# A change to a kernel

A Trainium2 kernel in raw Bass. Each change is traced through the code before it is run; then its result is given, and at the end why.

## The inputs

From the reference program:

~~~python
D_MODEL = 1024
BATCH = 1
SEQ = 512
DEPTH = 2
N_GROUPS = 4
GROUP_WIDTH = D_MODEL // N_GROUPS
D_MIX = N_GROUPS * GROUP_WIDTH
HEAD_DIM = 64
CHUNK = 64
EPS = 1e-6
MASK_VALUE = -1e30
MIN_POS = 1e-30
HA = GROUP_WIDTH // HEAD_DIM
DK_A = HEAD_DIM
DV_A = HEAD_DIM
HB = GROUP_WIDTH // HEAD_DIM
DK_B = HEAD_DIM // 2
DV_B = HEAD_DIM
GLA_GATE_RANK = 16
GLA_GATE_NORMALIZER = 16.0
HC = GROUP_WIDTH // HEAD_DIM
MLA_Q_RANK = 256
MLA_KV_RANK = 128
MLA_NOPE = 64
MLA_ROPE = 32
MLA_V = HEAD_DIM
ROPE_THETA = 10000.0
Q_BLOCK = 128
HD = GROUP_WIDTH // HEAD_DIM
DK_D = HEAD_DIM
DV_D = HEAD_DIM
GDN_CONV = 4
D_FF = 2816
FFN_CONV = 3
IN_SPLITS = (
    HA * DK_A, HA * DK_A, HA * DV_A, HA * DV_A,
    HB * DK_B, HB * DK_B, HB * DV_B, GLA_GATE_RANK, HB * DV_B,
    MLA_Q_RANK, MLA_KV_RANK, MLA_ROPE,
    HD * DK_D, HD * DK_D, HD * DV_D, HD, HD, HD * DV_D,
)
D_IN = sum(IN_SPLITS)
N_A_LAYERS = DEPTH // 2
N_B_LAYERS = DEPTH - N_A_LAYERS
MAIN_W = (3 * D_MODEL) // 4
def setup_inputs(seed=0):
    out = dict(first_inputs(seed))
    for name, value in second_inputs(seed + 1).items():
        if name != "x":
            out[name + "_2"] = value
    return out
def setup_inputs(seed=0):
    import zlib
    import numpy as np
    out = dict(_drawn_inputs(seed))
    spreads = {}
    factors = {'mla_q_norm_g': 2.733,
     'mem_2': 2.969,
     'a_norm_2': 8.0,
     'a_q_norm_2': 8.0,
     'a_k_norm_2': 8.0,
     'a_lambda_q1_2': 8.0,
     'a_lambda_k1_2': 6.183,
     'a_lambda_k2_2': 5.481,
     'a_subln_2': 8.0,
     'kv_norm_2': 8.0,
     'b_norm_2': 8.0,
     'mem_norm_2': 8.0,
     'mem_w_kv_2': 2.918,
     'mem_q_norm_2': 8.0,
     'mem_k_norm_2': 8.0}
    for name, (base, spread) in spreads.items():
        noise = np.random.default_rng([zlib.crc32(name.encode()), seed]).standard_normal(out[name].shape)
        drawn = base * np.exp(spread * noise) if base else spread * noise
        out[name] = jnp.asarray(drawn.astype(out[name].dtype))
    for name, factor in factors.items():
        out[name] = (out[name] * factor).astype(out[name].dtype)
    return out
~~~

## The kernel

This version passes the check below. Parts that the changes do not touch are left out, as marked.

~~~python
import numpy as np
import concourse.bass as bass
from concourse import mybir
from contextlib import ExitStack
F32 = mybir.dt.float32
F32R = mybir.dt.float32r
BF16 = mybir.dt.bfloat16
ACT = mybir.ActivationFunctionType
ALU = mybir.AluOpType
AX = mybir.AxisListType
P = 128
S = 512
# ... lines 13 to 28 left out
class Plan:
    def __init__(self):
        self.blocks = []
        self.units = []
        self.first = {}
    def unit(self, name, source, nk, pieces, rows=P, width=1):
        start = len(self.blocks)
        for k in range(nk):
            for w in range(width):
                mine = [(max(o - w * P, 0), c + max(w * P - o, 0), min(o + n, (w + 1) * P) - max(o, w * P))
                        for o, c, n in pieces if o < (w + 1) * P and o + n > w * P]
                self.blocks.append((source, k * P, rows, mine))
# ... lines 41 to 48 left out
    def slots(self):
        return -(-len(self.blocks) // SLOT_BLOCKS)
# ... lines 51 to 55 left out
def out_part(p, name, tiles):
    for i in range(KD):
        start = len(p.blocks)
        for k in tiles:
            p.blocks.append(("w_out", k * P, P, cols(P * i)))
        p.first[f"{name}{i}"] = len(p.units)
        p.units.append((f"{name}{i}", start, len(tiles)))
def layer_plan():
# ... lines 64 to 83 left out
    for h in range(4):
        p.unit(f"uq{h}", "mla_w_uq", 2, cols(96 * h, 96))
    for h in range(4):
        p.unit(f"uk{h}", "mla_w_ukv", 1, cols(128 * h, 64))
    while len(p.blocks) % 2:
        p.blocks.append(None)
# ... lines 90 to 128 left out
def laid_out(plan, sources):
    out = np.zeros((plan.slots, P, SLOT_BLOCKS * P), np.float32)
    for b, block in enumerate(plan.blocks):
# ... lines 132 to 253 left out
        self.eng, self.sem, self.count = eng, sem, {}
    def __call__(self, ins, sem=None):
        sem = sem or self.sem
# ... lines 257 to 269 left out
    def __call__(self, ins, sem=None):
        sem = sem or self.order.sem
# ... lines 272 to 311 left out
class Chip:
    SIGNALS = ("vec_step act_step pool_step dense_ready dense_used t_ready t_used v_ready v_used o_ready o_used  "
# ... lines 314 to 330 left out
        self.ring = sb("ring", RING * SLOT_BLOCKS * P)
# ... lines 332 to 368 left out
    def start(self):
        self.dense = Banks(self.psum[0:2], self.sem("dense_ready"), self.sem("dense_used"))
# ... lines 371 to 375 left out
    def sem(self, name):
        return self.flags[name]
# ... lines 378 to 385 left out
class Stream:
    def __init__(self, chip, plan, slot_of):
        self.chip, self.plan, self.slot_of = chip, plan, slot_of
        self.free_after = {i + RING: plan.last_unit_of(i) for i in range(plan.slots - RING)}
# ... lines 390 to 392 left out
    def load(self, sp, i):
        at = i % RING * SLOT_BLOCKS * P
        sp.dma_start(self.chip.ring[:, at:at + SLOT_BLOCKS * P], self.slot_of(i)).then_inc(self.chip.w_loaded[i % RING], 16)
    def first_loads(self, sp):
        for i in range(RING):
            self.load(sp, i)
        for b in range(RING):
            sp.wait_ge(self.chip.w_loaded[b], 16)
    def next_loads(self, sp, split):
        for b in range(RING):
            last = max(i for i in range(self.plan.slots) if i % RING == b)
            sp.wait_ge(self.chip.sem("lo_ready"), split.last_chunk(last) + 1)
            at = b * SLOT_BLOCKS * P
            sp.dma_start(self.chip.ring[:, at:at + SLOT_BLOCKS * P], self.slot_of(self.plan.slots + b)).then_inc(
                self.chip.w_loaded[b], 16)
# ... lines 408 to 414 stand in the diff
                    sp.wait_ge(self.chip.sem("lo_ready"), split.last_chunk(i - RING) + 1)
# ... lines 416 to 422 stand in the diff
        if i >= RING:
            pe.wait_ge(self.chip.w_loaded[i % RING], 16 * (i // RING))
    def units(self, *names):
        return self.plan.first[names[0]], self.plan.first[names[-1]] + 1
SPLIT_BLOCKS = 4
class Split:
    def __init__(self, chip, stream, u0, u1, tiles, before=0):
        self.chip, self.stream, self.tiles, self.before = chip, stream, tiles, before
        units = stream.plan.units
        b, end = units[u0][1], units[u1 - 1][1] + units[u1 - 1][2]
        self.chunks, self.chunk_of = [], {}
        while b < end:
            n = min(SPLIT_BLOCKS, end - b, SLOT_BLOCKS - b % SLOT_BLOCKS)
            for i in range(n):
                self.chunk_of[b + i] = (len(self.chunks), i)
# ... lines 438 to 440 left out
        for b, n in self.chunks:
            last = max(u for u in range(u0, u1) if units[u][1] < b + n)
            if units[last][1] + units[last][2] == b + n:
                self.used.append((last, "dense_ready", before + last - u0 + 1))
# ... lines 445 to 454 left out
    def scalar(self, act, u):
        self.scalar_chunks(act, len(list(self.until(0, u))))
# ... lines 457 to 492 left out
def split_product_steps(chip, pe, split, u, rhs, each=None):
    _, b0, nk = split.stream.plan.units[u]
    bank = chip.dense.fill(pe)
    for k in range(nk):
# ... lines 497 to 506 left out
        else:
            ins.then_inc(chip.sem("dense_ready"), 1)
# ... lines 509 to 512 left out
def product_steps(chip, pe, stream, u, rhs, m=P, each=None):
    _, b0, nk = stream.plan.units[u]
    bank = chip.dense.fill(pe)
    for k in range(nk):
# ... lines 517 to 522 left out
        if k == nk - 1:
            ins.then_inc(chip.sem("dense_ready"), 1)
# ... lines 525 to 528 left out
def dense_evac(chip, act, ops):
    bank = chip.dense.take(act)
    for i, (func, scale, dst, rows) in enumerate(ops):
        ins = act.activation(dst, bank[rows, :], func, scale=scale)
        if i == len(ops) - 1:
            ins.then_inc(chip.sem("dense_used"), 1)
class Meanwhile:
    def __init__(self, chip, stream, u0, u1, evac, rhs):
        self.chip, self.stream, self.u0, self.u1, self.evac, self.rhs = chip, stream, u0, u1, evac, rhs
# ... lines 538 to 545 left out
    def tensor(self, pe, n=99, blocks=None):
        self.walk = self.walk or self.steps(pe)
        if blocks:
            for _ in range(blocks):
                next(self.walk, None)
            return
        goal = min(self.made + n, self.u1)
        while self.made < goal:
            if next(self.walk, None) is None:
                return
    def scalar(self, act, n=99):
        for u in range(self.emptied, min(self.emptied + n, self.u1)):
            dense_evac(self.chip, act, self.evac[u - self.u0])
            self.emptied = u + 1
# ... lines 560 to 566 left out
def norm_sum(chip, pe, i, sq, width=S):
# ... lines 568 to 572 left out
def norm_rstd(chip, act, order, n, r, count=KD, size=D, width=S):
# ... lines 574 to 576 left out
def rstd(chip, act, order, dst, bank, size, done, bias="eps"):
# ... lines 578 to 585 left out
def input_stage(chip, stream, l, small_dram):
    nc = chip.nc
    chip.start()
    u0, u1 = stream.units("misc", "dz1")
# ... lines 590 to 595 left out
    split = Split(chip, stream, u0 + 1, u1, pairs_of(chip.t_r, DZS + 2 + KD, 4), before=1)
    with nc.Block() as block:
        @block.sync
        def _(sp):
            sp.dma_start(chip.small[:, 0:SMALL_COLS], small_dram).then_inc(chip.sem("small_in"), 16)
            stream.loads(sp, u0, u1, split)
# ... lines 602 to 618 left out
        def _(vec):
# ... lines 620 to 628 left out
            for i in range(1, len(evac)):
                split.vector(vec, u0 + i)
                if 0 <= i - 2 < 6:
                    n = i - 2
                    w = lambda j: chip.s("conv_d", 4 * n + j)
                    vec.wait_ge(chip.sem("dense_used"), i)
# ... lines 635 to 653 left out
def delta_stage(chip, stream):
    nc = chip.nc
    chip.start()
    u0, u1 = stream.units("ai0", "ag1")
# ... lines 658 to 666 left out
    meanwhile = Meanwhile(chip, stream, u0, u1, evac, chip.h)
# ... lines 668 to 677 left out
    U, W, WT, PT, R, STATE, VN = NT, N16T, N16, C32, N8, N4T, N4
# ... lines 679 to 688 left out
    of = lambda ap, e: spread(ap[:, 8 * e:8 * e + 8], CH)
    pair_view = lambda t0: chip.arena[:, t0 * S:(t0 + 2) * S]
    col = lambda x: slice(x * CH, (x + 1) * CH)
    half = lambda e: slice(64 * e, 64 * e + 64)
# ... lines 693 to 697 left out
    ring = Ring(chip.psum[2:8], chip.sem("t_ready"), [chip.sem(f"emptied{i}") for i in range(6)])
    at = {}
    with nc.Block() as block:
        @block.sync
        def _(sp):
            stream.loads(sp, u0, u1)
        @block.tensor
        def _(pe):
# ... lines 706 to 718 left out
            def product(name, e, lhsT, rhs):
                bank = fill(f"{name}{e}")
                for x in range(8):
                    for zz in range(2):
                        r = rhs[half(zz), half(zz)] if rhs is IDENT else rhs[e][half(zz), col(x)]
                        ins = pe.matmul(bank[half(zz), col(x)], lhsT[e][half(zz), col(x)], r, start=True, stop=True)
                made(ins)
            def gram(names, left, right):
                banks = [fill(n) for n in names]
                for t in range(TT):
                    for h in range(2):
                        for zz in range(2):
                            c = 2 * t + zz
                            for e in range(2):
                                ins = pe.matmul(banks[e][half(zz), col(2 * t + h)], left[h][half(e), col(c)], right[h][half(e), col(c)],
# ... lines 734 to 736 left out
            def crossed(names, left, right):
                banks = [fill(n) for n in names]
                for x in range(8):
                    for e in range(2):
                        for zz in range(2):
                            ins = pe.matmul(banks[zz][half(e), col(x)], left[e][half(zz), col(x)], right[e][half(zz), col(x)],
# ... lines 743 to 754 left out
            meanwhile.tensor(pe, blocks=3)
            for i in (0, 1):
                made(pe.matmul(fill(f"norm{i}"), chip.c("blk64"), sq[i], start=True, stop=True))
            meanwhile.tensor(pe, blocks=2)
# ... lines 759 to 778 left out
            meanwhile.tensor(pe, blocks=2)
            pe.wait_ge(chip.sem("kn_ready"), 4)
            gram(("gq0", "gq1"), k, q)
            meanwhile.tensor(pe, blocks=3)
            for e in range(2):
                pe.wait_ge(chip.sem("nt_ready"), e + 1)
                product("n", e, NT, IDENT)
                meanwhile.tensor(pe, blocks=2)
            for e in range(2):
# ... lines 788 to 791 left out
                meanwhile.tensor(pe, blocks=1)
            for e in range(2):
# ... lines 794 to 798 left out
                meanwhile.tensor(pe, blocks=1)
            for e in range(2):
# ... lines 801 to 803 left out
                meanwhile.tensor(pe, blocks=2)
            for e in range(2):
                after(f"n8_{e}", f"b{e}")
                product("c", e, N8, XT)
                meanwhile.tensor(pe, blocks=2)
            for e in range(2):
# ... lines 810 to 812 left out
                meanwhile.tensor(pe, blocks=1)
            for e in range(2):
                after(f"mid{e}", f"x16_{e}")
                product("d", e, X16, MID)
                meanwhile.tensor(pe, blocks=2)
            low = lambda zz: slice(64 * zz, 64 * zz + 32)
            high = lambda zz: slice(64 * zz + 32, 64 * zz + 64)
            for e in range(2):
# ... lines 821 to 834 left out
                meanwhile.tensor(pe, blocks=1)
            for e in range(2):
# ... lines 837 to 843 left out
                meanwhile.tensor(pe, blocks=1)
# ... lines 845 to 852 left out
            meanwhile.tensor(pe, blocks=1)
# ... lines 854 to 858 left out
            for c in range(1, NCH - 1):
                t, zz = c // 2, c % 2
                meanwhile.tensor(pe, blocks=1)
# ... lines 862 to 865 left out
                for h in range(2):
                    for e in range(2):
                        ins = pe.matmul(bank[half(e), col(h)], PT[zz][half(e), col(2 * t + h)], STATE[zz][half(e), col(2 * t + h)],
# ... lines 869 to 873 left out
            for x in range(8):
                t, h = x // 2, x % 2
                for zz in range(2):
                    for e in range(2):
                        ins = pe.matmul(outs[zz][half(e), col(x)], STATE[zz][half(e), col(x)], QE[h][half(e), col(2 * t + zz)],
# ... lines 879 to 883 left out
            for x in range(8):
                for zz in range(2):
                    for e in range(2):
                        ins = pe.matmul(banks[e][half(zz), col(x)], WT[zz][half(e), col(x)], STATE[zz][half(e), col(x)],
# ... lines 888 to 890 left out
            meanwhile.tensor(pe, blocks=2)
            after("ws0", "ws1")
            for x in range(8):
                for e in range(2):
                    for zz in range(2):
                        ins = pe.matmul(outs[zz][half(e), col(x)], VN[e][half(zz), col(x)], AT[e][half(zz), col(x)],
# ... lines 897 to 899 left out
            meanwhile.tensor(pe, blocks=4)
# ... lines 901 to 905 left out
        def _(act):
# ... lines 907 to 945 left out
            for e in range(2):
                empty(f"n8_{e}", N8[e])
            meanwhile.scalar(act, 1)
            for e in range(2):
                empty(f"x16_{e}", X16[e])
            meanwhile.scalar(act, 1)
            for e in range(2):
                empty(f"corner{e}", MID[e][:, 0:256], view=lambda bank: bank[:, 0:256])
            for e in range(2):
                empty(f"u{e}", U[e])
            empty("wt0", WT[0])
            for zz in range(2):
                empty(f"r{zz}", R[zz])
            meanwhile.scalar(act, 1)
            for zz in range(2):
# ... lines 961 to 970 stand in the diff
            tt, stt, ts = vec.tensor_tensor, vec.scalar_tensor_tensor, vec.tensor_scalar
            free = Chain(v)
            def take(name):
                return ring.full(vec, at[name]), ring.free(at[name])
            def copied(name, dst):
                bank, done = take(name)
                vec.tensor_copy(dst, bank).then_inc(done, 1)
            def added(name, dst):
                bank, done = take(name)
                tt(dst, dst, bank, ALU.add).then_inc(done, 1)
            ring.emptied(vec, at["gates"])
            v(tt(by_head(y), BA[:, 1], per_head(chip.s("dt", 0, 4)), ALU.add))
            v(stt(na, y, -1.0, y, ALU.mult, ALU.min))
            v(vec.tensor_copy(by_head(beta), BA[:, 0]), chip.sem("soft_ready"))
            vec.wait_ge(chip.sem("y_ready"), 1)
# ... lines 986 to 1099 left out
def gla_stage(chip, stream, group, names, evac, work):
    nc = chip.nc
    chip.start()
    u0, u1 = stream.units(*names)
    hgrn = group < 2
    nh, dk = (2, 64) if hgrn else (4, 32)
    nj = nh // 2
    n = work
    if hgrn:
# ... lines 1109 to 1124 left out
    SQ, OG, R = ([chip.t(n + nj * i + j) for j in range(nj)] for i in range(3))
# ... lines 1126 to 1136 left out
    meanwhile = Meanwhile(chip, stream, u0 if hgrn else u0 + 1, u1, evac, chip.h if hgrn else lambda k: chip.o((0, 1, 6, 7)[k]))
# ... lines 1138 to 1141 left out
    with nc.Block() as block:
        @block.sync
        def _(sp):
            stream.loads(sp, u0, u1)
        @block.tensor
        def _(pe):
            if not hgrn:
                product(chip, pe, stream, u0, lambda k: chip.t(MISC)[0:16, :])
            for j in range(nj):
                bank = chip.T.fill(pe)
                for t in range(TT):
                    ins = pe.transpose(bank[:, t * P:(t + 1) * P], vT[j][:, t * P:(t + 1) * P], chip.c("ident"))
                ins.then_inc(chip.sem("t_ready"), 1)
            def gram(bank, slot, x, y, j):
                for t in range(TT):
                    for h in range(2):
                        rows = slice((2 * j + h) * dk, (2 * j + h + 1) * dk)
                        for c in (2 * t, 2 * t + 1):
                            ins = pe.matmul(bank[parity(c), h, 256 * slot + t * CH:256 * slot + (t + 1) * CH],
                                            x[rows, chunk(c)], y[rows, chunk(c)], start=True, stop=True)
                return ins
            def diagonal(j):
                gram(chip.G.fill(pe), 0, k, q, j).then_inc(chip.sem("v_ready"), 1)
            def levels(j, pair):
                bank = chip.G.fill(pe)
# ... lines 1167 to 1174 stand in the diff
                            for z in range(2):
                                c = 4 * quad + 2 * i + z
                                at = (c // 2) * P
                                ins = pe.matmul(banks[z][:, 256 * i:256 * (i + 1)], part[parity(c), at:at + P],
                                                chip.decay_r[parity(c), 256 * half:256 * (half + 1)],
# ... lines 1180 to 1188 stand in the diff
                ins = pe.transpose(bank[:, t * P:(t + 1) * P], F1[:, t * P:(t + 1) * P], chip.c("ident"))
# ... lines 1190 to 1204 stand in the diff
            banks = [chip.T.fill(pe), chip.T.fill(pe)]
            for t in range(TT):
                for h in range(nh):
                    for c in (2 * t + 1, 2 * t):
                        if c < NCH - 1:
                            ins = pe.matmul(banks[1 - c % 2][h * dk:(h + 1) * dk, t * CH:(t + 1) * CH],
                                            KD_TOK[parity(c), t * P + h * dk:t * P + (h + 1) * dk], V_TOK[parity(c), t, h, :],
                                            start=True, stop=True)
                        if h == nh - 1 and c == NCH - 3:
# ... lines 1214 to 1220 stand in the diff
            pe.wait_ge(chip.sem("xl_ready"), 6)
            levels(0, LATE[2:4])
            for j in range(1, nj):
                diagonal(j)
                for pair in (EARLY, LATE[0:2], LATE[2:4]):
# ... lines 1226 to 1232 stand in the diff
                for c in range(NCH):
                    for h in (2 * j, 2 * j + 1):
# ... lines 1235 to 1241 stand in the diff
                        v = slice(64 * (h % 2), 64 * (h % 2) + 64)
                        for c in (2 * t, 2 * t + 1):
                            ins = pe.matmul(bank[v, c % 2, t * CH:(t + 1) * CH], V_TOK[parity(c), t, h, :],
# ... lines 1245 to 1254 stand in the diff
            act.preload_act_table_set(EXP_LN)
            if hgrn:
                act.wait_ge(chip.sem("f_ready"), 2)
                act.activation(F1, F1, ACT.Ln).then_inc(chip.sem("ln_ready"), 1)
                act.activation(F2, F2, ACT.Ln, scale=2.0 ** 60).then_inc(chip.sem("ln_ready"), 1)
            else:
                bank = chip.dense.take(act)
                a(act.activation(F1, bank, ACT.Identity, bias=chip.s("gk_b")), chip.sem("dense_used"))
                a.tell(chip.sem("y_ready"))
                act.wait_ge(chip.sem("soft_ready"), 1)
                a(act.activation(F2, F2, ACT.Exp))
                act.activation(F2, F2, ACT.Ln, bias=1.0).then_inc(chip.sem("ln_ready"), 1)
# ... lines 1267 to 1273 stand in the diff
                    for z in range(2):
                        bank = chip.T.full(act, first + 2 * quad + z)
                        dst = D[:, lv, 4 * CH * quad:4 * CH * (quad + 1)].rearrange("p l (i z c) -> p l i z c", i=2, z=2)[:, :, :, z, :]
                        act.activation(dst, bank.rearrange("p (i l c) -> p l i c", i=2, l=4), ACT.Exp,
                                       scale=1.0 if hgrn else 1.0 / 16.0).then_inc(chip.sem("t_used"), 1)
            exponentials(E_EARLY, 1)
# ... lines 1280 to 1286 stand in the diff
            for j in range(nj):
# ... lines 1288 to 1293 stand in the diff
            tt, stt, ts = vec.tensor_tensor, vec.scalar_tensor_tensor, vec.tensor_scalar
            free, cut = Chain(v), Chain(v)
            if hgrn:
                lb, one_less = chip.lbc[:, group:group + 1], chip.lbc[:, 2 + group:3 + group]
                v(ts(f, f, one_less, lb, ALU.mult, ALU.add))
                free(ts(F1, f, 2.0 ** -60, None, ALU.max), chip.sem("f_ready"))
                free(ts(F2, f, 1e-30, 2.0 ** -60, ALU.max, ALU.min), chip.sem("f_ready"))
                free(ts(k, k, one_less, None, ALU.mult))
                free(ts(gate[0], gate[0], chip.s(gain), None, ALU.mult))
                v(stt(q, q, HEAD ** -0.5, sig_q, ALU.mult, ALU.mult), chip.sem("q_ready"))
                vec.wait_ge(chip.sem("ln_ready"), 2)
                v(tt(F1, F1, F2, ALU.add), chip.sem("lg_ready"))
            else:
                v.tell(chip.sem("q_ready"))
                vec.wait_ge(chip.sem("y_ready"), 1)
# ... lines 1309 to 1376 left out
    def __init__(self, chip, units, banks, work, stat, negated=False):
        self.chip, self.units, self.negated = chip, units, negated
# ... lines 1379 to 1394 left out
    def tensor(self, pe, meanwhile=None):
        chip, n = self.chip, len(self.units)
        evacs = []
        for i in range(n + self.lag + 2):
            if meanwhile:
                meanwhile.tensor(pe, i)
            if i < n:
                u = self.units[i]
                masked = self.negated and u.mask is not None
                banks = [self.scores.fill(pe) for _ in u.pairs]
                for bank, (q, k) in zip(banks, u.pairs):
                    ins = pe.matmul(bank[:, 0:u.keys], q, k, start=True, stop=not masked)
                    if not masked:
                        ins.then_inc(chip.sem("s_ready"), 1)
                for bank in banks if masked else ():
                    pe.matmul(bank[:, u.keys - P:u.keys], chip.eye_b, u.mask, start=False, stop=True).then_inc(chip.sem("s_ready"), 1)
            if 0 <= i - self.lag - 1 < n:
                u = self.units[i - self.lag - 1]
                pe.wait_ge(chip.sem("w_ready"), i - self.lag)
                bank = chip.T.fill(pe)
                for b in range(u.keys // P):
                    ins = pe.transpose(bank[:, b * P:(b + 1) * P], self.prob[(i - self.lag - 1) % 4][0][:, b * P:(b + 1) * P], chip.c("ident"))
                ins.then_inc(chip.sem("t_ready"), 1)
                evacs.append(chip.T.filled)
            if 0 <= i - self.lag - 2 < n:
                u = self.units[i - self.lag - 2]
                if u.first:
                    self.obank = chip.O.fill(pe)
                pe.wait_ge(chip.sem("t_used"), evacs[i - self.lag - 2])
                nb = u.keys // P
                for b in range(nb):
                    ins = pe.matmul(self.obank[u.rows, u.cols], u.values(b), self.probT[(i - self.lag - 2) % 2][:, b * P:(b + 1) * P],
                                    start=b == 0, stop=b == nb - 1)
                if u.last:
                    ins.then_inc(chip.sem("o_ready"), 1)
    def scalar(self, act, a, meanwhile=None):
        chip, n = self.chip, len(self.units)
        front, back = Chain(a), Chain(a)
        for i in range(n + self.lag + 2):
            if meanwhile:
                meanwhile.scalar(act, i)
            alternate(self.exponentials(act, front, i) if i < n else iter(()), self.rest_scalar(act, back, i))
        front.turn()
        back.turn()
    def exponentials(self, act, c, i):
        chip, u = self.chip, self.units[i]
# ... lines 1441 to 1449 left out
        chip, n = self.chip, len(self.units)
# ... lines 1451 to 1460 left out
    def vector(self, vec, v, meanwhile=None):
# ... lines 1462 to 1470 left out
        chip, u = self.chip, self.units[i]
# ... lines 1472 to 1492 left out
        chip, u, w = self.chip, self.units[i], self.prob[i % 4]
# ... lines 1494 to 1514 left out
def latent_stage(chip, stream):
    nc = chip.nc
    chip.start()
    uq, _ = stream.units("uq0")
    ub, u1 = stream.units("outb0", f"outb{KD - 1}")
    PART = [chip.t(48 + k) for k in range(KD)]
    meanwhile = Meanwhile(chip, stream, ub, u1, [[(ACT.Copy, 1.0, part, ALL)] for part in PART], lambda k: chip.o(2 + k))
    cq, ckv, misc = [chip.t(CQ), chip.t(CQ + 1)], chip.t(CKV), chip.t(MISC)
    QH, KH = [chip.t(12 + h) for h in range(4)], [chip.t(16 + h) for h in range(4)]
    V_TOK = chip.t(20, 2).rearrange("p (t h d) -> p t h d", t=TT, h=4)
    SQ, R = [chip.t(22 + i) for i in range(3)], [chip.t(25), chip.t(26)]
    TMP, STAT = chip.t(27), chip.t(28)[:, 0:64]
    scale = 96 ** -0.5
    units = []
    for ht in range(2):
        for hp in range(2):
            h = 2 * ht + hp
            for t in range(TT):
                keys = (t + 1) * P
                units.append(Unit([(QH[h][0:96, t * P:keys], KH[h][0:96, 0:keys])], keys,
                                  (lambda b, h=h: V_TOK[:, b, h, :]), slice(64 * hp, 64 * hp + 64), slice(t * P, keys),
                                  mask=chip.c("causal"), first=hp == 0 and t == 0, last=hp == 1 and t == TT - 1,
                                  dst=chip.o(4 + ht), scale=scale))
    attn = Attention(chip, units, chip.psum[4:6], 29, STAT)
    paced = lambda **does: Later(range(99)).on(**{n: (lambda job, f=f: f()) for n, f in does.items()})
# ... lines 1540 to 1548 stand in the diff
                pe.wait_ge(chip.sem("sq_ready"), i + 1)
                ins = pe.matmul(bank, chip.c("ones"), SQ[i], start=i != 1, stop=i > 0)
                if i > 0:
                    ins.then_inc(chip.sem("t_ready"), 1)
            for h in range(4):
                product(chip, pe, stream, uq + h, lambda k: cq[k], m=96, each=lambda k: pe.wait_ge(chip.sem("q_ready"), k + 1))
            pe.wait_ge(chip.sem("q_ready"), 3)
            for h in range(4):
                product(chip, pe, stream, uq + 4 + h, lambda k: ckv, m=64)
            b0 = stream.plan.units[uq + 8][1]
            stream.arrived(pe, b0)
            for half in range(2):
                bank = chip.dense.fill(pe)
                for i in range(2):
                    t = 2 * half + i
                    ins = pe.matmul(bank[:, 256 * i:256 * i + 256], ckv[:, t * P:(t + 1) * P], stream.block(b0, 2), start=True, stop=True)
                ins.then_inc(chip.sem("dense_ready"), 1)
# ... lines 1566 to 1572 stand in the diff
        def _(act):
            a = Order(act, chip.sem("act_step"))
# ... lines 1575 to 1580 stand in the diff
                a(act.activation(QH[h][0:96, :], chip.dense.take(act)[0:96, :], ACT.Copy), chip.sem("dense_used"))
                a.tell(chip.sem("rope_ready"))
            for h in range(4):
                a(act.activation(KH[h][0:64, :], chip.dense.take(act)[0:64, :], ACT.Copy), chip.sem("dense_used"))
                if h == 0:
                    a(act.activation(KH[0][64:96, :], misc[64:96, :], ACT.Copy))
                    a.tell(chip.sem("rope_ready"))
            for half in range(2):
                bank = chip.dense.take(act).rearrange("p (t h d) -> p t h d", t=2, h=4)
                a(act.activation(V_TOK[:, 2 * half:2 * half + 2, :, :], bank, ACT.Copy), chip.sem("dense_used"))
            meanwhile.scalar(act, 2)
            attn.scalar(act, a, paced(scalar=lambda: meanwhile.scalar(act, 1)))
        @block.gpsimd
# ... lines 1594 to 1600 stand in the diff
            v = Order(vec, chip.sem("vec_step"))
            tt, stt = vec.tensor_tensor, vec.scalar_tensor_tensor
            vec.wait_ge(chip.sem("rstd_ready"), 1)
            for i in range(2):
                v(stt(cq[i], cq[i], chip.s("mq_g", i), R[0], ALU.mult, ALU.mult), chip.sem("q_ready"))
            vec.wait_ge(chip.sem("rstd_ready"), 2)
            v(stt(ckv, ckv, chip.s("mkv_g"), R[1], ALU.mult, ALU.mult), chip.sem("q_ready"))
            for x in QH + KH[0:1]:
                bank = chip.V.take(vec)
                v(tt(TMP[0:96, :], bank[0:96, :], chip.c("sinm")[0:96, :], ALU.mult), chip.sem("v_used"))
                v(tt(x[0:96, :], x[0:96, :], chip.c("cosm")[0:96, :], ALU.mult))
# ... lines 1612 to 1618 stand in the diff
def residual(chip, vec, v, src, gain, r, tmp, done=None):
    scaled, added = Chain(v), Chain(v)
    for k in range(KD + 1):
        last = scaled.last
        if k < KD:
            scaled(vec.scalar_tensor_tensor(src(k), src(k), gain(k), r, ALU.mult, ALU.mult))
        if k >= 1:
            vec.wait_ge(*last)
            added(vec.tensor_tensor(chip.x(k - 1), chip.x(k - 1), src(k - 1), ALU.add), done)
    added.turn()
def out_stage(chip, stream):
    nc = chip.nc
    chip.start()
    u0, u1 = stream.units("outc0", f"outc{KD - 1}")
    sq, r = [chip.t(50), chip.t(51)], chip.t(52)
    with nc.Block() as block:
        @block.sync
        def _(sp):
            stream.loads(sp, u0, u1)
# ... lines 1638 to 1646 left out
        def _(act):
            a = Order(act, chip.sem("act_step"))
            act.preload_act_table_set(EXP_LN)
            for k in range(KD):
                act.wait_ge(chip.sem("dense_used"), k + 1)
# ... lines 1652 to 1658 left out
        def _(vec):
            v = Order(vec, chip.sem("vec_step"))
            for k in range(KD):
                v(vec.tensor_tensor(chip.h(k), chip.h(k), chip.dense.take(vec), ALU.add), chip.sem("dense_used"))
# ... lines 1663 to 1665 left out
def glu_stage(chip, stream):
    nc = chip.nc
    chip.start()
    u0, u1 = stream.units("gate0", f"down{KD - 1}")
# ... lines 1670 to 1673 left out
    split = Split(chip, stream, u0, u1, pairs_of(chip.t_r, W, 3))
    sq, r = gate, conv[0]
    with nc.Block() as block:
        @block.sync
        def _(sp):
            stream.loads(sp, u0, u1, split)
# ... lines 1680 to 1693 left out
        def _(act):
# ... lines 1695 to 1700 left out
            for j in range(NFF + 2):
                if j < NFF:
# ... lines 1703 to 1706 left out
                    a(act.activation(gate[j % 2], chip.dense.take(act), ACT.Copy), chip.sem("dense_used"))
                    a.tell(chip.sem("gate_ready"))
                    split.scalar(act, u0 + 2 * j + 1)
                    a(act.activation(up[j % 2], chip.dense.take(act), ACT.Copy), chip.sem("dense_used"))
# ... lines 1711 to 1718 left out
            for k in range(KD):
# ... lines 1720 to 1722 left out
                act.activation(chip.h(k), bank, ACT.Copy).then_inc(chip.sem("dense_used"), 1)
# ... lines 1724 to 1729 left out
        def _(vec):
# ... lines 1731 to 1759 left out
            vec.wait_ge(chip.sem("dense_used"), 2 * NFF + KD)
# ... lines 1761 to 1781 left out
def late_project_stage(chip, stream, kind, layer, small_dram, pos_dram, mem_dram, work):
# ... lines 1783 to 1785 left out
    u0, u1 = stream.units("q0" if diff else "k0", "mv")
# ... lines 1787 to 1796 left out
    split = Split(chip, stream, u0, cut, tiles)
# ... lines 1798 to 1807 left out
    with nc.Block() as block:
        @block.sync
        def _(sp):
# ... lines 1811 to 1814 left out
            stream.loads(sp, u0, u1, split)
        @block.tensor
        def _(pe):
# ... lines 1818 to 1827 left out
            for u in range(cut, u1):
# ... lines 1829 to 1831 left out
                else:
# ... lines 1833 to 1840 left out
                    ins.then_inc(chip.sem("dense_ready"), 1)
        @block.scalar
        def _(act):
# ... lines 1844 to 1854 left out
            for u in range(u0, u1):
# ... lines 1856 to 1860 left out
                if n[:2] == "mk":
                    bank = chip.dense.take(act)
                    act.activation(KM[:, int(n[2]), :], bank[:, 0:MEM], ACT.Copy).then_inc(chip.sem("dense_used"), 1)
                elif n == "mv":
                    bank = chip.dense.take(act).rearrange("p (i c) -> p i c", i=2)
                    act.activation(VM, bank, ACT.Copy).then_inc(chip.sem("dense_used"), 1)
# ... lines 1867 to 1960 left out
def token_major_steps(chip, pe, split, u, h):
    b0, _ = split.stream.plan.units[u][1:]
    banks = [chip.dense.fill(pe), chip.dense.fill(pe)]
    for k in range(KD):
        w_hi, w_lo = split.block(pe, b0 + 2 * k, 2)
        hi, lo = h(k)
        for t in range(TT):
# ... lines 1968 to 1972 left out
            if k == KD - 1 and t % 2:
                ins.then_inc(chip.sem("dense_ready"), 1)
# ... lines 1975 to 1980 left out
def empty_values(chip, act, VT, name):
    i, half = int(name[1]), name[-1] == "b"
    bank = chip.dense.take(act).rearrange("p (t c) -> p t c", t=2)
    act.activation(VT[:, 2 * half:2 * half + 2, 256 * i:256 * i + 256], bank, ACT.Copy).then_inc(chip.sem("dense_used"), 1)
# ... lines 1985 to 1994 left out
    def tensor(self, pe, i):
        self.walk("tensor", (i + 1) % 2)
    def scalar(self, act, i):
        self.walk("scalar", (i + 1) % 2)
# ... lines 1999 to 2003 left out
def late_prepare_stage(chip, stream, layer, work):
    nc = chip.nc
    chip.start()
    u0, u1 = stream.units("g0", f"g{GATE - 1}")
# ... lines 2008 to 2012 left out
    split = Split(chip, stream, u0, u1, pairs_of(chip.h_r, 0, 4))
# ... lines 2014 to 2017 left out
    with nc.Block() as block:
        @block.sync
        def _(sp):
            stream.loads(sp, u0, u1, split)
# ... lines 2022 to 2037 left out
        def _(act):
            a = Order(act, chip.sem("act_step"))
            def empty(job):
                split.scalar(act, job[-1])
                for u in job:
                    dense_evac(chip, act, [(ACT.Copy, 1.0, chip.t(LG8 + u - u0), ALL)])
                    if (u - u0) % SIG_AFTER == SIG_AFTER - 1:
                        act.wait_ge(chip.sem("dense_used"), u - u0 + 1)
# ... lines 2046 to 2124 left out
    def tensor(self, pe, i):
        self.does["tensor"](self.made(i) - self.made(i - 1))
    def scalar(self, act, i):
        self.does["scalar"](self.made(i - 1))
    def vector(self, vec, i):
        self.does["vector"](self.made(i - 1))
def diff_stage(chip, stream, layer, work):
    nc = chip.nc
    chip.start()
    u0, u1 = stream.units("v0", f"g{GATE - 1}")
# ... lines 2135 to 2144 left out
    split = Split(chip, stream, u0, u1, pairs_of(chip.t_r, LSPLIT, 4))
# ... lines 2146 to 2148 left out
    chip.T = Banks(chip.psum[2:3], chip.sem("t_ready"), chip.sem("t_used"))
    chip.O = Banks(chip.psum[6:7], chip.sem("o_ready"), chip.sem("o_used"))
    attn = Attention(chip, diff_units(chip), chip.psum[3:6] + chip.psum[7:8], LCOS, chip.stat, negated=True)
    ready_chunks = lambda steps: min(len(split.chunks), v_chunks + 4 + steps // 4)
    with nc.Block() as block:
        @block.sync
        def _(sp):
            stream.loads(sp, u0, u1, split)
        @block.tensor
        def _(pe):
# ... lines 2159 to 2180 left out
            pe.wait_ge(chip.sem("dense_used"), 6)
            attn.tensor(pe, Pace(GATE * KD, tensor=lambda count: run(g_walk, count)))
        @block.scalar
        def _(act):
            a = Order(act, chip.sem("act_step"))
            def gates(steps):
                split.scalar_chunks(act, ready_chunks(steps))
                for g in range(gates.done, steps // KD):
                    dense_evac(chip, act, [(ACT.Copy, 1.0, chip.t(LG8 + g), ALL)])
                    gates.done = g + 1
                    if g % HALF == HALF - 1:
                        act.wait_ge(chip.sem("dense_used"), 6 + g + 1)
# ... lines 2193 to 2201 left out
            for i in range(n):
# ... lines 2203 to 2208 left out
                if i % 5 == 4:
                    for half in ("", "b"):
                        empty_values(chip, act, VT, f"v{i // 5}{half}")
# ... lines 2212 to 2371 left out
def late_out_stage(chip, stream, kind, work, out):
# ... lines 2373 to 2375 left out
    u0, u1 = stream.units("out0", f"out{KD - 1}")
# ... lines 2377 to 2382 left out
    split = Split(chip, stream, u0, u1, pairs_of(chip.t_r, LSPLIT, 4))
    with nc.Block() as block:
        @block.sync
        def _(sp):
            stream.loads(sp, u0, u1, split)
# ... lines 2388 to 2412 left out
        def _(act):
# ... lines 2414 to 2431 left out
            for k in range(KD):
                split.scalar(act, u0 + k)
                bank = chip.dense.take(act)
                a(act.activation(chip.h(k), bank, ACT.Copy), chip.sem("dense_used"))
# ... lines 2436 to 2443 left out
        def _(vec):
# ... lines 2445 to 2459 left out
            for k in range(KD + 1):
                if k < KD:
                    split.vector(vec, u0 + k)
                if k >= 1:
                    vec.wait_ge(chip.sem("dense_used"), k)
                    v(tt(chip.x(k - 1), chip.x(k - 1), chip.h(k - 1), ALU.add), chip.sem("res_ready"))
    chip.finish(chip.w_loaded)
def late_layer(chip, kind, layer, small_dram, pos_dram, mem_dram, w_dram, first_slot, out=None):
    plan = late_plan(kind)
    stream = Stream(chip, plan, lambda i: w_dram[first_slot + i, :, :])
    stream.kind = kind
# ... lines 2471 to 2478 left out
def setup_stage(chip, stream, const_dram, x_dram, lb_dram):
# ... lines 2480 to 2484 left out
    with nc.Block() as block:
        @block.sync
        def _(sp):
            half = KD // 2 * S
# ... lines 2489 to 2491 left out
            sp.dma_start(chip.xT[:, 0:half], x_dram[:, 0:half]).then_inc(chip.sem("x_in"), 16)
            sp.dma_start(chip.xT[:, half:], x_dram[:, half:]).then_inc(chip.sem("x2_in"), 16)
# ... lines 2494 to 2541 left out
        chip = Chip(nc, ctx)
# ... lines 2543 to 2593 left out
~~~

## The check

Each version is built for the chip and then run in the instruction-level simulator with its race detector on. The run must end, and the outputs must be finite and agree with the reference within bounds. A version can fail by a data race, a semaphore race, a deadlock, NaN or inf, wrong values, a read of memory that it has not written, or a refusal by the build. The simulator fills memory that was never written with NaN and refuses most reads of bytes that still belong to an earlier tile.

## Change 1, to the kernel above

~~~diff
--- before.py
+++ after.py
@@ -408,7 +408,7 @@
         for b in range(RING):
             loads = sum(1 for i in range(RING, self.plan.slots) if i % RING == b)
             sp.wait_ge(self.chip.w_loaded[b], 16 * (loads + 1))
-    def loads(self, sp, u0, u1, split=None):
+    def loads(self, sp, u0, u1, split=None, ahead=0):
         for i in range(RING, self.plan.slots):
             if u0 <= self.free_after[i] < u1:
                 if split and split.last_chunk(i - RING) is not None:
@@ -416,7 +416,7 @@
                     if split.before and split.chunks[0][0] > (i - RING) * SLOT_BLOCKS:
                         sp.wait_ge(self.chip.sem("dense_ready"), split.before)
                 else:
-                    sp.wait_ge(self.chip.sem("dense_ready"), self.free_after[i] - u0 + 1)
+                    sp.wait_ge(self.chip.sem("dense_ready"), min(self.free_after[i] + ahead, u1 - 1) - u0 + 1)
                 self.load(sp, i)
     def arrived(self, pe, b):
         i = b // SLOT_BLOCKS
@@ -961,10 +961,11 @@
                 act.wait_ge(chip.sem("o_ready"), zz + 1)
                 act.activation(by_tokens(pair_view(39))[:, zz], ring.full(act, at[f"o{zz}"]).rearrange("p (t h c) -> p t h c", t=TT, h=2),
                                ACT.Square).then_inc(chip.sem("sq_ready"), 1)
-            meanwhile.scalar(act)
+            meanwhile.scalar(act, 1)
             act.preload_act_table_set(EXP_LN)
             for h in range(2):
                 rstd_of(f"out{h}", RN[h], 64.0)
+            meanwhile.scalar(act)
         @block.vector
         def _(vec):
             v = Order(vec, chip.sem("vec_step"))
@@ -1167,8 +1168,10 @@
                 for slot, l in enumerate(pair):
                     ins = gram(bank, slot, D[:, l], D[:, l], j)
                 ins.then_inc(chip.sem("v_ready"), 1)
-            def decays(half):
+            def decays(half, between):
                 for quad in range(2):
+                    if quad:
+                        meanwhile.tensor(pe, blocks=between)
                     banks = [chip.T.fill(pe), chip.T.fill(pe)]
                     for i in range(2):
                         for part in (LF_HI, LF_LO):
@@ -1180,9 +1183,10 @@
                                                 start=i == 0 and part is LF_HI, stop=i == 1 and part is LF_LO, skip_group_check=True)
                                 if i == 1 and part is LF_LO:
                                     ins.then_inc(chip.sem("t_ready"), 1)
+            meanwhile.tensor(pe, blocks=3)
             pe.wait_ge(chip.sem("q_ready"), 1)
             diagonal(0)
-            meanwhile.tensor(pe, blocks=6)
+            meanwhile.tensor(pe, blocks=4)
             pe.wait_ge(chip.sem("lg_ready"), 1)
             bank = chip.T.fill(pe)
             for t in range(TT):
@@ -1190,15 +1194,15 @@
             ins.then_inc(chip.sem("t_ready"), 1)
             meanwhile.tensor(pe, blocks=2)
             pe.wait_ge(chip.sem("t_used"), LFT + 1)
-            decays(1)
-            meanwhile.tensor(pe, blocks=4)
+            decays(1, 1)
+            meanwhile.tensor(pe, blocks=3)
             bank = chip.T.fill(pe)
             pe.wait_ge(chip.sem("kd_ready"), 1)
             for t in range(TT):
                 ins = pe.transpose(bank[:, t * P:(t + 1) * P], D[:, KE, t * P:(t + 1) * P], chip.c("ident"))
             ins.then_inc(chip.sem("t_ready"), 1)
-            decays(0)
-            meanwhile.tensor(pe, blocks=2)
+            decays(0, 2)
+            meanwhile.tensor(pe, blocks=2 if hgrn else 1)
             pe.wait_ge(chip.sem("xl_ready"), 2)
             levels(0, EARLY)
             pe.wait_ge(chip.sem("t_used"), KDT + 1)
@@ -1214,7 +1218,7 @@
                             ins.then_inc(chip.sem("t_ready"), 1)
                         if h == nh - 1 and c == NCH - 2:
                             ins.then_inc(chip.sem("t_ready"), 1)
-            meanwhile.tensor(pe, blocks=4)
+            meanwhile.tensor(pe, blocks=3 if hgrn else 2)
             pe.wait_ge(chip.sem("xl_ready"), 4)
             levels(0, LATE[0:2])
             meanwhile.tensor(pe, blocks=2)
@@ -1226,7 +1230,7 @@
                     meanwhile.tensor(pe, blocks=2)
                     levels(j, pair)
             if nj == 1:
-                meanwhile.tensor(pe, blocks=4)
+                meanwhile.tensor(pe, blocks=3)
             for j in range(nj):
                 bank = chip.G.fill(pe)
                 pe.wait_ge(chip.sem("state_ready"), NCH - 1)
@@ -1235,7 +1239,7 @@
                         v = slice(64 * (h % 2), 64 * (h % 2) + 64)
                         pe.matmul(bank[v, c % 2, (c // 2) * CH:(c // 2 + 1) * CH], STATE[:, chunk(c)], QM[h][:, chunk(c)],
                                   start=c < 2, stop=False, skip_group_check=True)
-                meanwhile.tensor(pe, blocks=2)
+                meanwhile.tensor(pe, blocks=2 if hgrn else 1)
                 pe.wait_ge(chip.sem("cut_ready"), j + 1)
                 for t in range(TT):
                     for h in (2 * j, 2 * j + 1):
@@ -1245,10 +1249,11 @@
                                             A[j][parity(c), h % 2, t * CH:(t + 1) * CH], start=False, stop=t == TT - 1,
                                             skip_group_check=True)
                 ins.then_inc(chip.sem("v_ready"), 1)
-            meanwhile.tensor(pe)
+            meanwhile.tensor(pe, blocks=2 if hgrn else 1)
             for j in range(nj):
                 pe.wait_ge(chip.sem("sq_ready"), j + 1)
                 pe.matmul(chip.T.fill(pe), chip.c("blk64"), SQ[j], start=True, stop=True).then_inc(chip.sem("t_ready"), 1)
+            meanwhile.tensor(pe)
         @block.scalar
         def _(act):
             a = Order(act, chip.sem("act_step"))
@@ -1267,7 +1272,11 @@
             for j in range(nj):
                 bank = chip.T.full(act, VT + j).rearrange("p (t h d) -> p t h d", t=TT, h=2)
                 act.activation(V_TOK[:, :, 2 * j:2 * j + 2, :], bank, ACT.Copy).then_inc(chip.sem("t_used"), 1)
+            if not hgrn:
+                meanwhile.scalar(act, 1)
             act.activation(LF_HI, chip.T.full(act, LFT), ACT.Copy).then_inc(chip.sem("hi_ready"), 1)
+            if not hgrn:
+                meanwhile.scalar(act, 1)
             def exponentials(first, half):
                 lv = slice(0, 4) if half == 0 else slice(4, 8)
                 for quad in range(2):
@@ -1280,7 +1289,7 @@
             meanwhile.scalar(act, 1)
             act.activation(KD_TOK, chip.T.full(act, KDT), ACT.Copy).then_inc(chip.sem("t_used"), 1)
             exponentials(E_LATE, 0)
-            meanwhile.scalar(act)
+            meanwhile.scalar(act, 2 if hgrn else 3)
             for j in range(nj):
                 bank = chip.G.full(act, OUT + j)
                 act.activation(in_pair(SQ, j), by_pair(bank), ACT.Square).then_inc(chip.sem("sq_ready"), 1)
@@ -1288,6 +1297,7 @@
                 act.activation(R[j], chip.T.full(act, NORM + j), ACT.Ln, bias=chip.c("eps"), scale=1.0 / 64.0).then_inc(chip.sem("t_used"), 1)
                 act.wait_ge(chip.sem("t_used"), NORM + j + 1)
                 act.activation(R[j], R[j], ACT.Exp, scale=-0.5).then_inc(chip.sem("rstd_ready"), 1)
+            meanwhile.scalar(act)
         @block.vector
         def _(vec):
             v = Order(vec, chip.sem("vec_step"))
@@ -1540,9 +1550,10 @@
     with nc.Block() as block:
         @block.sync
         def _(sp):
-            stream.loads(sp, uq, u1)
+            stream.loads(sp, uq, u1, ahead=2)
         @block.tensor
         def _(pe):
+            meanwhile.tensor(pe, 2)
             for i in range(3):
                 if i != 1:
                     bank = chip.T.fill(pe)
@@ -1566,7 +1577,8 @@
             for i, x in enumerate(QH + KH[0:1]):
                 pe.wait_ge(chip.sem("rope_ready"), i + 1)
                 pe.matmul(chip.V.fill(pe)[0:96, :], chip.c("ropem")[0:96, 0:96], x[0:96, :], start=True, stop=True).then_inc(chip.sem("v_ready"), 1)
-            meanwhile.tensor(pe, 2)
+                if i in (1, 3):
+                    meanwhile.tensor(pe, 1)
             pe.wait_ge(chip.sem("tab_ready"), 1)
             attn.tensor(pe, paced(tensor=lambda: meanwhile.tensor(pe, 1)))
         @block.scalar
@@ -1575,6 +1587,7 @@
             act.preload_act_table_set(EXP_LN)
             for i, x in enumerate(cq + [ckv]):
                 act.activation(SQ[i], x, ACT.Square).then_inc(chip.sem("sq_ready"), 1)
+            meanwhile.scalar(act, 2)
             rstd(chip, act, a, R[0], chip.T.take(act), 256.0, chip.sem("rstd_ready"))
             rstd(chip, act, a, R[1], chip.T.take(act), 128.0, chip.sem("rstd_ready"))
             for h in range(4):
@@ -1594,7 +1607,7 @@
         def _(pool):
             p = Order(pool, chip.sem("pool_step"))
             for k, part in enumerate(PART):
-                pool.wait_ge(chip.sem("dense_used"), 10 + k + 1)
+                pool.wait_ge(chip.sem("dense_used"), (10 if k >= 2 else 0) + k + 1)
                 p(pool.tensor_tensor(chip.h(k), chip.h(k), part, ALU.add))
         @block.vector
         def _(vec):
@@ -1612,7 +1625,7 @@
                 v(tt(x[0:96, :], x[0:96, :], TMP[0:96, :], ALU.add))
             for h in range(1, 4):
                 v(vec.tensor_copy(KH[h][64:96, :], KH[0][64:96, :]))
-            vec.wait_ge(chip.sem("dense_used"), 10)
+            vec.wait_ge(chip.sem("dense_used"), 12)
             v.tell(chip.sem("tab_ready"))
             attn.vector(vec, v)
     chip.finish()
~~~

### Trace

1. Hunks in order.
- `loads`: new `ahead=0`; the `dense_ready` threshold becomes `min(free_after + ahead, u1 - 1) - u0 + 1`.
- `delta_stage` scalar: one unit is evacuated before `rstd_of`, the rest after.
- `gla_stage` tensor: `decays(half, between)` interleaves dense blocks between quads; block counts are redistributed; the final drain moves after the norm matmuls.
- `gla_stage` scalar: for GLA, one evacuation before and one after the `LF_HI` copy; then 2 or 3 instead of all; the rest after `rstd_ready`.
- `latent_stage`: `ahead=2`; outb0 and outb1 run first; outb2 and outb3 run inside the rope loop; two evacuations follow the squares; pool and vector thresholds on `dense_used` change.

2. `loads` with the default. For every other stage `free_after[i] < u1`, so `min(free_after, u1 - 1)` equals `free_after`. Nothing changes there.

3. Do PE and Activation still take dense banks in the same order in the GLA branch? The dense pair is `chip.psum[0:2]`, so fill number n needs `dense_used` n-2. The u0 product is fill 1, and meanwhile unit m (from 0) is fill m+2. It therefore needs the u0 evacuation plus m-1 meanwhile evacuations. The rhs list `(0, 1, 6, 7)` gives 4 blocks per unit; eight output units make 32 blocks. The unit count is taken from KD output tiles, and one yield per block is taken from the shape of `product_steps`, whose yield lines are left out.

4. GLA blocks by hand. 3+4 blocks cover unit 0 and idx 4-6 of unit 1. Unit 1 needs only the F1 evacuation, which comes early on Activation. Then 2 blocks: idx 8 opens unit 2 and needs unit 0 emptied. Activation empties it just before `LF_HI`, and unit 0 was complete at idx 3, before PE waited on `lg_ready`. The cycle suspected there (Activation waits for PE, PE for `lg_ready`, the vector engine for Activation) does not exist, because the `ln_ready` activations precede that evacuation.

5. A middle trip. After `LF_HI`, Activation wants unit 1, complete at idx 7, and PE issues that before `pe.wait_ge(chip.sem("t_used"), LFT + 1)`. `decays(1, 1)` spends idx 9; the next 3 blocks reach idx 12, opening unit 3, which needs units 0 and 1 emptied; both precede `exponentials(E_EARLY, 1)`. Unit 2 ends at idx 11, before the KE transpose, so Activation's next `meanwhile.scalar(act, 1)` is met. `decays(0, 2)` and 1 more end unit 3 at idx 15. The state section's 2 open unit 4 at idx 16, needing units 0-2 emptied, which is the evacuation before `KD_TOK`.

6. The GLA end. 2 more blocks reach idx 19. The j=1 loop adds 6, reaching idx 25; unit 5 needs units 0-3 emptied and unit 6 needs 0-4, both met by `meanwhile.scalar(act, 2 if hgrn else 3)` after the late exponentials. Two output trips add idx 26 and 27. The extra block idx 28 opens unit 7 and needs units 0-5, exactly the 1+1+1+3 evacuated before the squares. PE then waits on `sq_ready`, issues the norms, and finishes idx 29-31; Activation empties units 6 and 7 after its rstd work. No cycle.

7. The HGRN branch uses 8-deep units with `chip.h`; unit m is fill m+1 and needs m-1 emptied. Blocks: 3+4+2+1+3+2+2+3+2+3+2+2 = 29 before the norms. Unit 2 opens at idx 16, after `decays(0, 2)`, needing one evacuation, already after the early exponentials. Unit 3 opens at idx 24, needing two; Activation has 1+2 before the square, and its third, unit 2, ends at idx 23, before the output accumulation. A fifth unit would open only after the norms. The order holds.

8. Could the T indices (`LFT`, `KDT`, `NORM`) shift? Dense blocks use `chip.dense`, not `chip.T`, and `decays` still fills four T banks each in the same order. The indices stand.

9. Delta. PE is not edited. Could PE's closing lines demand more dense evacuations before the out norms than Activation now gives? Printed PE blocks come to 49 through `blocks=4`; PE lines 901-905 and Activation lines 907-945 are left out, so the exact total cannot be formed. Deferring the evacuations only matters if more than two units are outstanding there; the printed lines show no such excess. As for the table set, the Trainium skill's ScalarE page says the back end places a load before any activation that needs one, so a later evacuation under another function costs time, not values.

10. Latent counts. PE's dense order is now outb0, outb1 (1, 2), four q (3-6), four k (7-10), two V halves (11, 12), then outb2 onward (13-18). Activation: squares, two evacuations, 4+4+2, two evacuations, then paced ones. The orders match. Fill 3 needs `dense_used` 1; Activation reaches it after the squares without waiting for T. PE needs `sq_ready` for T, incremented before. Fill 13, after rope i=1, needs 11, and fill 14 needs 12; Activation gets through V from `dense_ready` 11 and 12, already issued, so the rope loop cannot lock.

11. Thresholds. Pool k=0 waits 1, k=1 waits 2, k=2 waits 13, k=7 waits 18: each is its PART evacuation. The vector wait of 12 covers the second V half, so `tab_ready` still implies `V_TOK` is written. All the increments are on Activation, a strict FIFO.

12. Early PART writes: t48 and t49 are now written before cq, ckv and misc are consumed. Do they alias? `CQ`, `CKV` and `MISC` have their values in left-out lines; the named latent temporaries occupy 12-28 and attention starts at 29, with PART already live beside attention. No overlap is shown. The rhs `chip.o(2 + k)` comes from an earlier stage, whose block has ended, as cq does.

13. Ring reuse under `ahead=2`. For uq+j with j up to 7, the unit ends at dense count j+3 and the wait is j+3: exact. For an output unit at j=9+k with k at least 2, the end is k+11 and the wait k+12, conservative until the cap. At the cap and for the V unit the margin is no tighter than the former one (11 of 12 against 9 of 10; 17 of 18 both ways); whether a slot ends exactly there depends on left-out plan lines. Is outb0's slot present before uq0 runs? uq through outb1 is about 18 blocks; `arrived` waits for it, and its load hangs on a unit before uq if the ring spans that distance. `RING` and `SLOT_BLOCKS` are not printed.

14. Weighing. No printed line shows a cycle or an unordered pair. The riskiest new accesses are PART0 and PART1 with the early outb weights; `(10 if k >= 2 else 0) + k + 1` and `min(self.free_after[i] + ahead, u1 - 1)` close their ordering. The residue is a deadlock or race through unprinted ring or tile constants. The expectation is a pass.

Verdict before the run: it passes the check (chance of passing: 80 in 100).

### Result

The version passed the check. It also gave the right result on a Trainium2 chip.

## Why change 1 passed

A near version failed with a data race:

~~~text
RaceCondition: Single-core race (core 0)
WRITE(ring) without proper synchronization with prior op READ(ring) which is PE instruction #2036, but this WRITE is only synchronized with PE instructions through #2034. The current op is SDMA packets on HWDGE queue of SP (qSPDynamicHW) engines 0,1,2,3,4,5,6,7,8,9,10,11,12,13,14,15 (#28 on engine 0).
Prior Instruction I-3863 :  PE Matmult out=[dt.float32@banks_set+256:[[4096, 128], [1, 256]]] in=[dt.float32@ring_set+7936:[[8192, 128], [1, 256]], dt.float32@arena_set+5760:[[28672, 128], [1, 128]]] start_tensor_calc=True stop_tensor_calc=True tile_size=(128, 128) tile_position=(0, 0)  update:S[dense_ready_0]++1
[cut]
~~~

From that version to this one:

~~~diff
--- before.py
+++ after.py
@@ -409,5 +409,5 @@
             loads = sum(1 for i in range(RING, self.plan.slots) if i % RING == b)
             sp.wait_ge(self.chip.w_loaded[b], 16 * (loads + 1))
-    def loads(self, sp, u0, u1, split=None):
+    def loads(self, sp, u0, u1, split=None, ahead=0):
         for i in range(RING, self.plan.slots):
             if u0 <= self.free_after[i] < u1:
@@ -417,5 +417,5 @@
                         sp.wait_ge(self.chip.sem("dense_ready"), split.before)
                 else:
-                    sp.wait_ge(self.chip.sem("dense_ready"), self.free_after[i] - u0 + 1)
+                    sp.wait_ge(self.chip.sem("dense_ready"), min(self.free_after[i] + ahead, u1 - 1) - u0 + 1)
                 self.load(sp, i)
     def arrived(self, pe, b):
@@ -1551,5 +1551,5 @@
         @block.sync
         def _(sp):
-            stream.loads(sp, uq, u1)
+            stream.loads(sp, uq, u1, ahead=2)
         @block.tensor
         def _(pe):
~~~

The change most easily breaks at ring reuse in `latent_stage`. PE now issues outb0 and outb1 first, so `dense_ready` counts 1 and 2 are theirs, q takes 3 to 6, k takes 7 to 10, and the two V halves take 11 and 12. For the q, k and V units a threshold of `free_after - u0 + 1` is then two short. `ahead=2` adds those two; `u1 - 1` caps it at the last unit.

The near version lacks this. Its message names a matmul reading 256 ring columns from 7936, the end of an 8192-column ring. The stationary operand starts at arena column 5760 = 11 × 512 + 128: likely `ckv` at t=1, the second matmul of V half 0 (count 11). The reload was ordered only through #2034, likely the last k product (count 10). So its slot's last unit gave 10, and here gives 12, the second V half. That slot's reload thus waits for both halves.

In the kernel before the change count 10 was that second half, so the old formula was exact.

The rule comes from the code and the message: a reload must wait for the count of the last read of its slot. The Trainium skill's TensorE page has MATMULs complete in program order, so a count covers the earlier reads. This version passed in the simulator and on the chip.

The trace in hindsight. Step 13 decided it, finding the wait that `ahead=2` shifts. False there: "11 of 12 against 9 of 10". The message, read with the order of counts, puts the near version's wait at 10, so V likely spans two units, uq+8 and uq+9, and the new wait is 12 of 12; 11 would leave half 1 unordered. Likewise "an output unit at j=9+k" should be 10+k, giving a wait of k+13 before the cap, and "17 of 18 both ways" should be 18 of 18. Step 14 ties the `ahead` threshold to the early outb weights; those are read at counts 1 and 2, which the old threshold already covered, and the reads that needed the shift are those of V. Steps 9, 12 and 13 rested on left-out lines. The pass settles the doubts over delta evacuations, tile aliasing and whether outb0's slot is loaded; 5760 likely places `CKV` at tile 11, clear of 48 to 55.

To carry over. When units are issued earlier than their plan order, recount every semaphore threshold derived from plan indices, and check the ring reload against the last matmul that reads the slot, counting every bank fill, not only every named unit.
